# A change to a kernel

A Trainium2 kernel in Tile. Each change is traced through the code before it is run; then its result is given, and at the end why.

## The inputs

From the reference program:

~~~python
D_MODEL = 2048
BATCH = 1
SEQ = 512
DEPTH = 2
DEC_BATCH = 1
DEC_SEQ = 64
PAST_LEN = 128
CHUNK = 64
N_EVEN = (DEPTH + 1) // 2
N_ODD = DEPTH // 2
A_HEADS = 8
A_HEAD_DIM = 128
A_WIDTH = A_HEADS * A_HEAD_DIM
IDX_HEADS = 16
IDX_DIM = 64
IDX_W_SCALE = (IDX_HEADS * IDX_DIM) ** -0.5
TOPK_MAX = 256
A_QBLOCK = 32
N_BUCKETS = 32
MAX_DISTANCE = 128
B_HEAD_DIM = 64
B_WIDTH = D_MODEL
B_HEADS = B_WIDTH // B_HEAD_DIM
B_GROUPS = 4
B_HPG = B_HEADS // B_GROUPS
B_STATE = 128
CONV_W = 4
B_CONV_DIM = B_WIDTH + 2 * B_GROUPS * B_STATE
DT_MIN = 1e-3
DT_MAX = 1e-1
C_HEADS = 16
Q_LORA = 512
KV_LORA = 512
QK_NOPE = 128
QK_ROPE = 64
V_DIM = 128
C_WIDTH = C_HEADS * V_DIM
ROPE_THETA = 10000.0
MLA_SCALE = (QK_NOPE + QK_ROPE) ** -0.5
C_QBLOCK = 128
ALPHA = (2 * DEPTH) ** 0.25
BETA = (8 * DEPTH) ** -0.25
EPS = 1e-5
SPLIT0 = (A_WIDTH, A_WIDTH, A_WIDTH, A_WIDTH, IDX_HEADS * IDX_DIM, IDX_DIM, IDX_HEADS, B_WIDTH, B_CONV_DIM, B_HEADS)
W_IN0 = sum(SPLIT0)
~~~

The reference program's inputs, by name, type and shape:

~~~text
x_prompt: float32 [1, 512, 2048]
x_sample: float32 [1, 64, 2048]
cache_a_k: float32 [1, 1, 128, 8, 128]
cache_a_v: float32 [1, 1, 128, 8, 128]
cache_a_kidx: float32 [1, 1, 128, 64]
state_b_conv: float32 [1, 1, 3, 3072]
state_b_ssm: float32 [1, 1, 32, 64, 128]
cache_c_latent: float32 [1, 1, 128, 512]
cache_c_krope: float32 [1, 1, 128, 64]
t5_bias: float32 [32, 8]
w_in0: float32 [1, 2048, 10352]
w_out0: float32 [1, 3072, 2048]
conv_w: float32 [1, 4, 3072]
conv_b: float32 [1, 3072]
dt_bias: float32 [1, 32]
a_log: float32 [1, 32]
d_skip: float32 [1, 32]
ssm_norm_w: float32 [1, 2048]
ln0_g: float32 [1, 2048]
ln0_b: float32 [1, 2048]
w_in1: float32 [1, 2048, 3136]
q_norm_w: float32 [1, 512]
kv_norm_w: float32 [1, 512]
w_uq: float32 [1, 512, 3072]
w_ukv: float32 [1, 512, 4096]
w_out1: float32 [1, 2048, 2048]
ln1_g: float32 [1, 2048]
ln1_b: float32 [1, 2048]
~~~

## The kernel

This version passes the check below. Parts that the changes do not touch are left out, as marked.

~~~python
import math
from contextlib import ExitStack
import numpy as np
import concourse.bass as bass
import concourse.tile as tile
from concourse import mybir
from concourse._compat import with_exitstack
import concourse._compat as _compat
def _warn_once_fixed(msg, *args, **kwargs):
    kwargs.pop("level", None)
    pass
_compat.warn_once_per_call_stack = _warn_once_fixed
# ... lines 13 to 22 left out
OP = mybir.AluOpType
AX = mybir.AxisListType
PSUM = bass.MemoryType.PSUM
DRAM = bass.MemoryType.DRAM
T = 576
TP = 512
TS = 64
HALF = 288
# ... lines 31 to 45 left out
GC = G_D + 16
# ... lines 47 to 56 left out
def tile_step(ctx, tc, io, units, n_units):
    nc = tc.nc
    V, A, PL, PE, SP = nc.vector, nc.scalar, nc.gpsimd, nc.tensor, nc.sync
    gp = ctx.enter_context(tc.tile_pool(name="gp", bufs=1))
    wp = ctx.enter_context(tc.tile_pool(name="wp", bufs=4))
    xp = ctx.enter_context(tc.tile_pool(name="xp", bufs=1))
    sm = ctx.enter_context(tc.tile_pool(name="sm", bufs=4))
    pp = ctx.enter_context(tc.tile_pool(name="pp", bufs=2, space=PSUM))
    dp = ctx.enter_context(tc.tile_pool(name="dp", bufs=1, space=DRAM))
    mixs = dp.tile([24, 128, T], F32, name="mixs")
    ys = dp.tile([16, 128, T], F32, name="ys")
    gts = dp.tile([16, 128, T], F32, name="gts")
    gsc = dp.tile([8, 128, 640], F32, name="gsc")
# ... lines 70 to 87 stand in the diff
        lo = wp.tile([128, 1024], F32R, name="wlo", tag="wlo")
        parts = [(raw[:, :n], slice(0, n))] if not isinstance(raw, tuple) else [
            (r[:, :512], slice(512 * q, 512 * q + 512)) for q, r in enumerate(raw)]
        for r, c in parts:
            A.copy(hi[:, c], r)
            eng.tensor_sub(lo[:, c], r, hi[:, c].bitcast(F32))
        wts["hi", u], wts["lo", u] = hi, lo
        wts["raw", u] = None
    def w_extra(u, pool):
        w_load(u)
        raw = wts["raw", u]
        hi, lo = (pool.tile([128, 1024], F32R, name=f"x{i}{u}", tag=f"x{i + 2 * (u % 4)}") for i in range(2))
        A.copy(hi, raw)
        V.tensor_sub(lo, raw, hi.bitcast(F32))
# ... lines 102 to 108 stand in the diff
        raw, hi, lo = (wts[a, u] for a in ("raw", "hi", "lo"))
        if load:
            SP.dma_start(raw[:, c], dram_ap(io["wall"], units[u][0] + 256 * q, [[1024, 128], [1, 256]]))
        else:
            A.copy(hi[:, c], raw[:, c])
            V.tensor_sub(lo[:, c], raw[:, c], hi[:, c].bitcast(F32))
    def w_get(u):
        w_split(u)
        w_split(u + 1)
        return wts["hi", u], wts["lo", u]
    def w_ahead(u):
        w_split(u + 2)
        w_load(u + 3)
        w_load(u + 4)
    bg = []
    width = [2]
    def spawn(g):
        bg.append(g)
        return g
    def tick(n=1):
        for _ in range(n):
            for g in list(bg[:width[0]]):
                try:
                    next(g)
                except StopIteration:
                    bg.remove(g)
    def drain():
        while bg:
            tick()
    ucur = [0]
    def take():
        ucur[0] += 1
        return ucur[0] - 1
    def mm3(out, hi, lo, xh, xl, start, stop):
        for a, b, s in ((hi, xh, 0), (hi, xl, 1), (lo, xh, 2)):
            for hf in range(2):
                PE.matmul(out(hf), a, b(hf), start=start and s == 0, stop=stop and s == 2)
    def psd():
        return pp.tile([128, 2, 512], F32, name="pd", tag="d")
    def pss():
        return pp.tile([128, 512], F32, name="ps", tag="s")
    def pst():
        return pp.tile([128, 512], F32, name="pt", tag="t")
    def dense_block(mv, nk, post, m=128, mid=None):
        ps = psd()
        for u8 in range(nk // 8):
            u = take()
            hi, lo = w_get(u)
            if mid is not None and u8 == 1:
                mid()
            for q in range(2):
                for kk in range(4 * q, 4 * q + 4):
                    k = u8 * 8 + kk
                    xh, xl = mv(k)
                    mm3(lambda hf: ps[:m, hf, :HALF], hi[:, kk * 128:kk * 128 + m], lo[:, kk * 128:kk * 128 + m],
                        lambda hf: xh[:, hf * HALF:(hf + 1) * HALF], lambda hf: xl[:, hf * HALF:(hf + 1) * HALF],
                        k == 0, k == nk - 1)
                if q == 0:
                    w_ahead(u)
                else:
                    wts["hi", u] = wts["lo", u] = None
                if not (q == 1 and u8 == nk // 8 - 1):
                    tick()
        post(ps)
        tick()
    def dense_pair(mv, nk, posts, pre=None, every=2):
        pss_ = [psd(), psd()]
        for u8 in range(nk // 8):
            us = [take(), take()]
            ww = []
            for u in us:
                w_split(u)
                ww.append((wts["hi", u], wts["lo", u]))
            w_load(us[1] + 1)
            for kk in range(8):
# ... lines 184 to 186 left out
                xh, xl = mv(k)
                for ps, (hi, lo) in zip(pss_, ww):
                    mm3(lambda hf: ps[:, hf, :HALF], hi[:, kk * 128:kk * 128 + 128], lo[:, kk * 128:kk * 128 + 128],
                        lambda hf: xh[:, hf * HALF:(hf + 1) * HALF], lambda hf: xl[:, hf * HALF:(hf + 1) * HALF],
                        k == 0, k == nk - 1)
                if kk == 0:
                    w_split(us[1] + 1)
                    w_load(us[1] + 2)
                if (kk + 1) % every == 0 and k < nk - 1:
                    tick()
            for u in us:
                wts["hi", u] = wts["lo", u] = None
        for ps, post in zip(pss_, posts):
            post(ps)
            tick()
    def ev(ps):
        return ps[:, :, :HALF]
    def two(ap):
        return ap.rearrange("p (h n) -> p h n", h=2)
    cg = gp.tile([128, GC], F32, name="cg")
    ident = cg[:, G_ID:G_ID + 128]
    onecol = cg[:, G_ONE:G_ONE + 1]
    def stat_rows(srcs, count, ln, c0, n, outs, early=False, fill=()):
        tiles = [(c, min(128, c0 + n - c)) for c in range(c0, c0 + n, 128)]
        w = len(tiles)
        p = pst()
        for j, s in enumerate(srcs):
            for i, (c, m) in enumerate(tiles):
# ... lines 215 to 217 left out
        fill = list(fill)
        st = sm.tile([128, 6, 8], F32, name="st", tag="st", bufs=2)
        ns = len(srcs)
        V.tensor_scalar(st[:, 0:ns, 0:w], p[:, 0:16].rearrange("p (a b) -> p a b", b=8)[:, :ns, 0:w],
                        1.0 / count, None, op0=OP.mult)
        x, r, t = st[:, 5, 0:w], st[:, 3, 0:w], st[:, 4, 0:w]
        mean, nm = st[:, 0, 0:w], st[:, 2, 0:w]
        def spread(v, o):
            p1 = pss()
            p2 = pst() if n > 512 else None
            for i, (c, m) in enumerate(tiles):
                d = p1[:, c - c0:c - c0 + m] if i < 4 else p2[:, :m]
                PE.matmul(d, v[:, i:i + 1].to_broadcast([128, 128]), ident[:, 128 - m:], start=True, stop=True)
            k = min(n, 512)
            A.copy(o[:, c0:c0 + k], p1[:, :k])
            if n > 512:
                V.tensor_copy(o[:, c0 + 512:c0 + n], p2[:, :n - 512])
        if ln:
            V.tensor_scalar(nm, mean, -1.0, None, op0=OP.mult)
            V.tensor_mul(t, mean, mean)
            V.scalar_tensor_tensor(x, st[:, 1, 0:w], EPS, t, op0=OP.add, op1=OP.subtract)
        else:
            V.tensor_scalar(x, mean, EPS, None, op0=OP.add)
        V.tensor_scalar(t.bitcast(I32), x.bitcast(I32), 1, None, op0=OP.logical_shift_right)
        V.tensor_scalar(r.bitcast(I32), t.bitcast(I32), -1, 0x5f3759df, op0=OP.mult, op1=OP.add)
        for _ in range(3):
            V.scalar_tensor_tensor(t, r, -0.5, r, op0=OP.mult, op1=OP.mult)
# ... lines 245 to 249 left out
            V.scalar_tensor_tensor(r, t, 1.5, r, op0=OP.add, op1=OP.mult)
# ... lines 251 to 253 left out
        yield lambda d: [PE.matmul(d[:, c - c0:c - c0 + m], nm[:, i:i + 1].to_broadcast([128, 128]),
                                   ident[:, 128 - m:], start=False, stop=i == w - 1) for i, (c, m) in enumerate(tiles)]
# ... lines 256 to 262 left out
    def softmax_parts(big, npt, qk, vn, vs, out):
        S, PT = {}, {}
        for step in range(7):
# ... lines 266 to 268 left out
            if 0 <= j < 5:
                s = S.pop(j)
                p = pst()
                pt = big.tile([128, 512], F32, name="pt", tag="pt", bufs=npt)
                if j < 4:
                    for k in range(j + 1):
                        PE.transpose(p[:, k * 128:(k + 1) * 128], s[:, k * 128:(k + 1) * 128], ident)
                    A.copy(pt[:, 0:(j + 1) * 128], p[:, 0:(j + 1) * 128])
                else:
                    for a in range(2):
                        PE.transpose(p[:96, 128 * a:128 * a + 128], s[:, 96 * a:96 * a + 96], ident)
                    A.copy(pt[:96, 0:128].rearrange("p (a n) -> p a n", n=64),
# ... lines 281 to 283 left out
            if j >= 0:
                pt = PT.pop(j)
# ... lines 286 to 294 left out
    def normalise(s, n, rows_, nm, scale=1.0, src=None):
        sums = sm.tile([128, 2], F32, name="sums", tag="sums")
        A.activation(s[:rows_, :n], (s if src is None else src)[:rows_, :n], AF.Exp, bias=nm[:rows_], scale=scale,
                     accum_out=sums[:rows_, 0:1])
        V.reciprocal(sums[:rows_, 1:2], sums[:rows_, 0:1])
        V.tensor_scalar(s[:rows_, :n], s[:rows_, :n], sums[:rows_, 1:2], None, op0=OP.mult)
    fpool = [tc.alloc_tile_pool(name="fp", bufs=20)]
    lp = tc.alloc_tile_pool(name="lp", bufs=1, side="right")
    def f():
        return fpool[0].tile([128, 584], F32, name="f", tag="f")
    def fr():
        return fpool[0].tile([128, 584], F32R, name="fr", tag="f")
    xh = [xp.tile([128, T], F32R, name=f"xh{k}") for k in range(16)]
    xl = [xp.tile([128, T], F32R, name=f"xl{k}") for k in range(16)]
    cl = lp.tile([128, LC], F32, name="cl")
    xraw = {}
    def x_load(k):
        if k < 16:
            xraw[k] = f()
            SP.dma_start(xraw[k][:, :T], io["xT"][k])
    def x_split(k):
        r = xraw.pop(k)
        A.copy(xh[k], r[:, :T])
        V.tensor_sub(xl[k], r[:, :T], xh[k].bitcast(F32))
# ... lines 319 to 354 left out
        for src, n in ((ikp, 512), (iks, 192)):
# ... lines 356 to 362 left out
    def small_proj(b):
# ... lines 364 to 382 left out
        A.activation(z, z, AF.Exp, scale=-1.0)
        V.tensor_scalar(w, z, 2.0, None, op0=OP.add)
# ... lines 385 to 390 left out
        V.scalar_tensor_tensor(q, q, 1.0, z, op0=OP.add, op1=OP.mult)
        V.tensor_scalar(w, dtx, 0.0, None, op0=OP.max)
        V.scalar_tensor_tensor(dtn, q, 2.0, w, op0=OP.mult, op1=OP.add)
# ... lines 394 to 410 left out
        for a, m in enumerate((cen, tri)):
            p, p2 = pss(), pst()
# ... lines 413 to 464 left out
    def t5_prep():
# ... lines 466 to 476 left out
        for h in range(8):
            p, p2 = pss(), pst()
# ... lines 479 to 489 left out
    mvx = lambda k: (xh[k], xl[k])
    iqs = {}
    def post_iq(j):
        def post(ps):
            if j == 0:
                for i in (1, 2, 3):
                    W[i] = f()
            X_ = []
            for par in range(2):
                x = lp.tile([128, T], F32R, name="iqx", tag="RG"[par], bufs=2)
                a, b = (slice(0, 64), slice(64, 128))[::1 if par == 0 else -1]
                pv = ps[a, :, :HALF]
                A.copy(two(x[a]), pv)
                V.tensor_sub(two(x[b]), pv, two(x[a].bitcast(F32)))
                X_.append(x)
            spawn(idx_pair(j, X_))
            if j == 7:
                spawn(topk())
# ... lines 508 to 517 left out
    dense_pair(mvx, 16, [post_b0, post_iq(0)], pre=pre_x)
# ... lines 519 to 525 left out
    def post_conv(cb, key):
        def post(ps):
            raw = f()
            PL.memset(raw[:, 0:3], 0.0)
            PL.tensor_scalar(raw[:, 515:518], cl[:, L_ST + 3 * cb:L_ST + 3 * cb + 3], 1.0, None, op0=OP.mult)
            A.copy(raw[:, 3:291], ps[:, 0, 0:288])
            A.copy(raw[:, 291:515], ps[:, 1, 0:224])
            A.copy(raw[:, 518:582], ps[:, 1, 224:288])
            PL.tensor_scalar(bco[:, cb, 0, :], raw[:, 512:515], 1.0, None, op0=OP.mult)
            PL.tensor_scalar(bco[:, cb, 1, :], raw[:, 579:582], 1.0, None, op0=OP.mult)
            acc = f()
            a = acc[:, :579]
            w = lambda j: cw[:, 4 * cb + j:4 * cb + j + 1]
            V.tensor_scalar(a, raw[:, 0:579], w(0), cbias[:, cb:cb + 1], op0=OP.mult, op1=OP.add)
            for j in range(1, 4):
                V.scalar_tensor_tensor(a, raw[:, j:j + 579], w(j), a, op0=OP.mult, op1=OP.add)
            A.activation(raw[:, :579], a, AF.Tanh)
            V.scalar_tensor_tensor(raw[:, :579], raw[:, :579], 1.0, a, op0=OP.add, op1=OP.mult)
            X[key] = raw
# ... lines 545 to 548 left out
    def silu_from(ps, dst=None):
        zh, th = f(), f()
        A.activation(two(zh[:, :T]), ev(ps), AF.Copy, scale=0.5)
        A.activation(th[:, :T], zh[:, :T], AF.Tanh)
        V.scalar_tensor_tensor(zh[:, :T], th[:, :T], 1.0, zh[:, :T], op0=OP.add, op1=OP.mult)
        return zh
    def post_z(key):
        def post(ps):
            X[key] = silu_from(ps)
# ... lines 558 to 560 left out
    def ssd(g):
# ... lines 562 to 567 left out
        p, p2 = pss(), pst()
# ... lines 569 to 578 left out
        p, p2 = pss(), pst()
# ... lines 580 to 634 left out
        for j in range(4):
# ... lines 636 to 678 left out
            t1 = lp.tile([128, 448], F32, name="tmp", tag="tmp", bufs=2)
# ... lines 680 to 696 left out
        rb = f()
# ... lines 698 to 719 left out
    def post_a(kind, h):
        def post(ps):
            if kind == "g":
                ATT["g", h] = silu_from(ps)
                return
            t = f()
            A.copy(two(t[:, :T]), ev(ps))
            ATT[kind, h] = t
            if kind == "k":
                SP.dma_start(fo["ak"][h], t[:, :T])
            if kind == "v":
                SP.dma_start(fo["av"][h], t[:, :T])
        return post
    def attn_a(h, ap_):
# ... lines 734 to 748 left out
        p, p2 = pss(), pst()
# ... lines 750 to 752 left out
        def hl(n, tag, bufs=1):
            return [ap_.tile([128, n], F32R, name=tag, tag=tag + x, bufs=bufs) for x in "hl"]
# ... lines 755 to 785 left out
        for step in range(6):
# ... lines 787 to 789 left out
            if j >= 0:
                s = S.pop(j)
                p = pst()
                if j < 4:
# ... lines 794 to 797 left out
                    src = p[:, 0:128 * (j + 1)].rearrange("p (k n) -> p k n", n=128)
# ... lines 799 to 827 left out
    for kind, h in order[:-1]:
        dense_block(mvx, 16, post_a(kind, h))
        if kind == "v":
            if ap_ is None:
                drain()
                lp.release()
                ap_ = tc.alloc_tile_pool(name="apool", bufs=1, side="right", reuse_waits="tile")
            spawn(attn_a(h, ap_))
    ar = []
    arp = []
# ... lines 838 to 842 left out
    def pre_m(k):
        if k == 16:
            drain()
            for i in W:
                W[i] = None
            ap_.release()
            arp.append(tc.alloc_tile_pool(name="arp", bufs=1, side="right", reuse_waits="tile"))
            ar.extend(arp[0].tile([128, T if a < 8 else 704], F32R, name=f"ar{a}") for a in range(16))
# ... lines 851 to 853 left out
    def m_conv(k):
        m_load(k)
        r = mraw.pop(k)
        h, l = mvm(k)
        A.copy(h[:, :T], r[:, :T])
        V.tensor_sub(l[:, :T], r[:, :T], h[:, :T].bitcast(F32))
    def mvm(k):
        return (xh[k], xl[k]) if k < 16 else (ar[k - 16][:, :T], ar[k - 8][:, :T])
    Y, XR = {}, {}
    S12 = []
    def res_load(o, src, tile_=None):
        if o < 16 and o not in XR:
            XR[o] = f() if tile_ is None else tile_
            SP.dma_start(XR[o][:, :T], src[o])
            if src is ys:
                c = G_LN + 16 + o
                A.activation(XR[o][:, :T], XR[o][:, :T], AF.Identity, bias=cg[:, c:c + 1])
    def post_out(o, src):
        def post(ps, c=slice(0, T), eng=PL):
            if o not in Y:
                res_load(o, src)
                Y[o] = f()
            x, y = XR[o], Y[o]
            n = c.stop - c.start
            v = two if n == T else (lambda ap: ap)
            V.scalar_tensor_tensor(v(y[:, c]), v(x[:, c]), ALPHA, ev(ps) if n == T else ps, op0=OP.mult, op1=OP.add)
            if not S12:
                S12.extend([f(), f()])
                A.copy(S12[0][:, :T], y[:, :T])
                A.activation(S12[1][:, :T], y[:, :T], AF.Square)
            else:
                A.activation(x[:, c], y[:, c], AF.Square)
                eng.tensor_add(S12[0][:, c], S12[0][:, c], y[:, c])
                eng.tensor_add(S12[1][:, c], S12[1][:, c], x[:, c])
            if c.stop == T:
                XR[o] = None
            if 1 < o + 1 < 16:
                res_load(o + 1, src)
        return post
    LNR = []
    o_src = [io["xT"]]
    dense_block(mvx, 16, post_a("g", 7), mid=lambda: [m_conv(k) for k in range(4)])
    dense_pair(mvm, 24, [post_out(0, io["xT"]), post_out(1, io["xT"])], pre=pre_m, every=1)
    for o in range(2, 15):
        dense_block(mvm, 24, post_out(o, io["xT"]))
    ou = [take() for _ in range(3)]
    qu = [take() for _ in range(8)]
    for u in ou + qu[:1]:
        w_split(u)
    w_load(qu[1])
    w_load(qu[2])
    arp.append(tc.alloc_tile_pool(name="lnp", bufs=1, side="right", reuse_waits="tile"))
    LNR.extend(arp[1].tile([128, T], F32, name=f"lnr{j}") for j in range(2))
    cq = []
    with tc.manual_schedule():
        hc = [slice(0, HALF), slice(HALF, T)]
        po = [psd(), psd()]
        o15 = post_out(15, io["xT"])
        def out_half(hf, k0, k1):
            for k in range(k0, k1):
                w = slice(128 * (k % 8), 128 * (k % 8) + 128)
                hi, lo = wts["hi", ou[k // 8]], wts["lo", ou[k // 8]]
                mh, ml = mvm(k)
                for i, (m, x) in enumerate(((hi, mh), (hi, ml), (lo, mh))):
                    PE.matmul(po[hf][:, 0, :HALF], m[:, w], x[:, hc[hf]], start=(k == 0 and i == 0),
                              stop=(k == 23 and i == 2))
        def ext(e, eng):
            u = qu[4 + e]
            w_load(u)
            raw = wts["raw", u]
            for q in range(2):
                h, l, c = ar[4 * e + q][:, :512], ar[4 * e + 2 + q][:, :512], slice(512 * q, 512 * q + 512)
                A.copy(h, raw[:, c])
                eng.tensor_sub(l, raw[:, c], h.bitcast(F32))
            wts["raw", u] = None
            if e < 2:
                w_load(u + 2)
        def sub(o, hf):
            y = Y[o][:, hc[hf]]
            PL.tensor_add(y, y, LNR[1][:, hc[hf]])
        def scale(o, hf):
            y, c = Y[o][:, hc[hf]], G_LN + o
            V.scalar_tensor_tensor(y, y, cg[:, c:c + 1], LNR[0][:, hc[hf]], op0=OP.mult, op1=OP.mult)
            A.activation(xh[o][:, hc[hf]], y, AF.Identity, bias=cg[:, c + 16:c + 17])
        def rest(o, hf):
            c = G_LN + 16 + o
            V.scalar_tensor_tensor(xl[o][:, hc[hf]], Y[o][:, hc[hf]], cg[:, c:c + 1], xh[o][:, hc[hf]].bitcast(F32),
                                   op0=OP.add, op1=OP.subtract)
            if hf == 1:
                SP.dma_start(ys[o], Y[o][:, :T])
        def tiles_(o0, o1, hf, between={}):
            for o in range(o0, o1):
                scale(o, hf)
# ... lines 947 to 951 left out
        def release(us):
            for u in us:
                wts["hi", u] = wts["lo", u] = None
        LAG = 2
        pq = [psd(), psd()]
        def quad(s0, s1):
            for s in range(s0, s1):
                hf, i = divmod(s, 16 + LAG)
                for p in range(2):
# ... lines 961 to 963 left out
                    for b in (2 * p, 2 * p + 1):
                        out = pq[p][:, b % 2, :HALF]
                        if k < 8:
                            w = slice(128 * k, 128 * k + 128)
                            hi, lo = wts["hi", qu[b]][:, w], wts["lo", qu[b]][:, w]
                        else:
                            q, w = (k - 8) // 4, slice(128 * (k % 4), 128 * (k % 4) + 128)
                            hi, lo = ar[4 * b + q][:, w], ar[4 * b + 2 + q][:, w]
                        for j, (m, x) in enumerate(((hi, xh[k]), (hi, xl[k]), (lo, xh[k]))):
                            PE.matmul(out, m, x[:, hc[hf]], start=(k == 0 and j == 0), stop=(k == 15 and j == 2))
                    if k == 15:
                        for b in (2 * p, 2 * p + 1):
                            if hf == 0:
                                cq.append(f())
                            A.copy(cq[b][:, hc[hf]], pq[p][:, b % 2, :HALF])
        out_half(0, 0, 24)
        o15(po[0][:, 0, :HALF], hc[0], V)
        st = stat_rows(S12, 2048, True, 0, HALF, LNR, early=True)
# ... lines 982 to 985 left out
        w_split(qu[1])
        w_load(qu[3])
# ... lines 988 to 995 left out
        w_split(qu[2])
        w_load(qu[4])
# ... lines 998 to 1000 left out
        w_split(qu[3], PL)
        w_load(qu[5])
        sub(7, 0)
        o15(po[1][:, 0, :HALF], hc[1], PL)
        release(ou)
        fill = [lambda: scale(8, 0), lambda: scale(9, 0), lambda: rest(8, 0), lambda: scale(10, 0),
                lambda: rest(9, 0), lambda: scale(11, 0), lambda: rest(10, 0), lambda: rest(11, 0)]
        st = stat_rows(S12, 2048, True, HALF, HALF, LNR, early=True, fill=fill)
# ... lines 1009 to 1011 left out
        ext(0, PL)
# ... lines 1013 to 1027 left out
        w_load(nu)
        w_load(nu + 1)
        quad(9, 11)
        next(st)
        for o in range(16):
            sub(o, 1)
        quad(11, 12)
        tiles_(12, 16, 0)
        quad(12, 15)
        tiles_(0, 4, 1)
        quad(15, 20)
        for a in range(4, 16, 2):
            tiles_(a, a + 2, 1)
            quad(16 + a, 18 + a)
        release(qu[:4])
        w_split(nu)
# ... lines 1044 to 1061 stand in the diff
        s = f()
        A.activation(s[:, :T], ts_[0][:, :T], AF.Square)
        for j in range(1, 4):
            q = f()
            A.activation(q[:, :T], ts_[j][:, :T], AF.Square)
            PL.tensor_add(s[:, :T], s[:, :T], q[:, :T])
        yield
        yield
        rb = f()
        rg = stat_rows([s], 512, False, 0, T, [rb])
        next(rg)
        yield
        next(rg)
        yield
# ... lines 1076 to 1094 stand in the diff
            A.dma_start(dst[b:b + 32, :T], src[b + 32:b + 64, :T])
            A.dma_start(dst[b + 32:b + 64, :T], src[b:b + 32, :T])
    ropet = []
    def rope_load():
        for a in range(2):
            ropet.append(f())
            SP.dma_start(ropet[a][:, :T], io["rope"][:, a])
    def rope(t, sw, n):
        PL.tensor_mul(sw[:n, :T], sw[:n, :T], ropet[1][:n, :T])
        V.tensor_mul(t[:n, :T], t[:n, :T], ropet[0][:n, :T])
        V.tensor_add(t[:n, :T], t[:n, :T], sw[:n, :T])
    def post_kr(ps):
        t, sw = f(), f()
        A.copy(two(t[:64, :T]), ev(ps)[:64])
        swap_halves(sw, t, 64)
        spawn(finish_kr(t, sw))
    def finish_kr(t, sw):
        yield
        rope(t, sw, 64)
# ... lines 1114 to 1133 stand in the diff
    def half_unit(ps, hi, lo, base, mh, ml, n):
        for k in range(4):
            w = slice(base + 128 * k, base + 128 * k + 128)
            mm3(lambda hf: ps[:, hf, :n], hi[:, w], lo[:, w],
                lambda hf: mh[k][:, hf * n:(hf + 1) * n], lambda hf: ml[k][:, hf * n:(hf + 1) * n], k == 0, k == 3)
            if k == 1:
                tick()
    for p_ in range(8):
        if p_ % 2 == 0:
            u = take()
            hi, lo = w_get(u)
        ps = psd()
        half_unit(ps, hi, lo, 512 * (p_ % 2), cqh, cql, HALF)
# ... lines 1147 to 1149 left out
        A.copy(two(t[:, :T]), ev(ps))
# ... lines 1151 to 1154 left out
        tick()
    finish_qr(7, *turn)
    drain()
    ropet.clear()
    fpool[0].release()
    cp = tc.alloc_tile_pool(name="cp", bufs=2, reuse_waits="tile")
# ... lines 1161 to 1164 left out
    for d0, n, src in ((0, 512, krs[:, 0:512]), (512, 128, io["krp"]), (640, 64, krs[:, 512:576])):
        r = cp.tile([128, 512], F32, name="s", tag="s", bufs=2)
        SP.dma_start(r[0:64, :n], src)
        SP.dma_start(r[64:128, :n], src)
        A.copy(krh[:, d0:d0 + n], r[:, :n])
        V.tensor_sub(krl[:, d0:d0 + n], r[:, :n], krh[:, d0:d0 + n].bitcast(F32))
    def attn_c(h, knh, knl, qr, vn):
        par = h % 2
        vc = slice(128 * par, 128 * par + 128)
        g = cp.tile([128, T], F32, name="gate", tag="gate", bufs=1)
        SP.dma_start(g, gts[h])
        def qk(i):
# ... lines 1177 to 1179 left out
            qs, ks = slice(q0, q0 + r), slice(k0, k0 + n)
            PE.matmul(p[:r, :n], xh[h][:, qs], knh[:, ks], start=True, stop=False)
            PE.matmul(p[:r, :n], xh[h][:, qs], knl[:, ks], start=False, stop=False)
            PE.matmul(p[:r, :n], xl[h][:, qs], knh[:, ks], start=False, stop=False)
            PE.matmul(p[:r, :n], qr[:, qs], krh[:, ks], start=False, stop=False)
            PE.matmul(p[:r, :n], qr[:, qs], krl[:, ks], start=False, stop=True)
            if i < 4:
                V.memset(p[0:64, 128 * i + 64:128 * i + 128], NEG)
            nm = sm.tile([128, 2], F32, name="nmc", tag="nmc")
            V.tensor_reduce(nm[:r, 0:1], p[:r, :n], axis=AX.X, op=OP.max)
            V.tensor_scalar(nm[:r, 1:2], nm[:r, 0:1], -C_SCALE, None, op0=OP.mult)
            s = cp.tile([128, 512], F32, name="s", tag="s", bufs=2)
            normalise(s, n, r, nm[:, 1:2], scale=C_SCALE, src=p)
# ... lines 1193 to 1199 stand in the diff
                done[h] = 1
        for _ in softmax_parts(cp, 2, qk, lambda kt: vn[:, kt, vc],
                               lambda a: vn[:96, 4 + a, vc], out):
            yield
    def need(h):
        while h >= 0 and h not in done:
            tick()
    width[0] = 1
    for pr_ in range(8):
        u = take()
        hi, lo = w_get(u)
        for par in range(2):
            h = 2 * pr_ + par
            ps = psd()
            half_unit(ps, hi, lo, 512 * par, cqh, cql, HALF)
            A.copy(two(xh[h]), ev(ps))
            V.tensor_sub(two(xl[h]), ev(ps), two(xh[h].bitcast(F32)))
            if par == 0:
                w_ahead(u)
            tick()
# ... lines 1220 to 1222 left out
        for par in range(2):
            x = cp.tile([128, T], F32R, name="qrx", tag="qrx", bufs=4)
            a, b = (slice(0, 64), slice(64, 128))[::1 if par == 0 else -1]
            A.copy(x[a], t[a])
            V.tensor_sub(x[b], t[a], x[a].bitcast(F32))
            qrx.append(x)
        u = take()
        hi, lo = w_get(u)
        kns = []
        for par in range(2):
            ps = psd()
            half_unit(ps, hi, lo, 512 * par, lah, lal, 352)
# ... lines 1235 to 1237 left out
            A.copy(two(kh), ps[:, :, :352])
            V.tensor_sub(two(kl), ps[:, :, :352], two(kh.bitcast(F32)))
            kns.append((kh, kl))
            if par == 0:
                w_ahead(u)
            tick()
        u = take()
        hi, lo = w_get(u)
        need(2 * pr_ - 3)
        vn = cp.tile([128, 6, 256], F32, name="vn", tag="vn", bufs=2)
        for tt in range(3):
            ps = psd()
            for hf in range(2):
                c0, m = tok[2 * tt + hf]
                for k in range(4):
                    w = slice(256 * k, 256 * k + 256)
                    for s, (a, b) in enumerate(((lah, hi), (lal, hi), (lah, lo))):
# ... lines 1255 to 1258 left out
                if hf == 0:
                    tick()
            m = tok[2 * tt][1]
            A.copy(vn[:m, 2 * tt:2 * tt + 2], ps[:m, :, :256])
            tick()
        for par in range(2):
            spawn(attn_c(2 * pr_ + par, *kns[par], qrx[par], vn))
    def pre_o(k):
        need(k)
        if k == 15:
            drain()
            cp.release()
# ... lines 1271 to 1277 stand in the diff
    dense_pair(mvx, 16, [post_out(0, ys), post_out(1, ys)], pre=pre_o, every=1)
    for o in range(2, 12):
        dense_block(mvx, 16, post_out(o, ys))
        if o >= 8:
            w_extra(n_units - 12 + o, tp)
    us = []
    for b in range(4):
        us.append([take(), take()])
        for u in us[b]:
            w_split(u)
        res_load(12 + b, ys)
    LNR.extend(tp.tile([128, T], F32, name=f"lnr{j}") for j in range(2))
    with tc.manual_schedule():
        pb = [psd(), psd()]
        cut = 320
        hc = [slice(0, cut), slice(cut, T)]
        hn = [cut, T - cut]
        bank = [[pb[b % 2][:, b // 2, :n] for b in range(4)] for n in hn]
        posts = [post_out(12 + b, ys) for b in range(4)]
        def half(b, hf, k0=0, k1=16):
            c = hc[hf]
            for k in range(k0, k1):
                w = slice(128 * (k % 8), 128 * (k % 8) + 128)
                hi, lo = wts["hi", us[b][k // 8]], wts["lo", us[b][k // 8]]
                for i, (m, x) in enumerate(((hi, xh[k]), (hi, xl[k]), (lo, xh[k]))):
                    PE.matmul(bank[hf][b], m[:, w], x[:, c], start=(k == 0 and i == 0), stop=(k == 15 and i == 2))
        def sums(b, hf, eng):
            posts[b](bank[hf][b], hc[hf], eng)
        def fin(o, hf, eng):
# ... lines 1307 to 1309 left out
            if eng is A:
                A.activation(d, y, AF.Identity, scale=cg[:, j:j + 1], bias=cg[:, j + 16:j + 17])
            else:
                eng.tensor_scalar(d, y, cg[:, j:j + 1], cg[:, j + 16:j + 17], op0=OP.mult, op1=OP.add)
            if hf == 0:
                SP.dma_start(fo["y"][o, :, hc[0]], y)
            elif o == p:
                src = Y[p][:, cut - n:T].rearrange("p (a n) -> p a n", n=n)
                SP.dma_start(fo["y"][o - 1:o + 1, :, hc[1]].rearrange("a p n -> p a n"), src)
        def norm0(o):
            y = Y[o][:, hc[0]]
            eng = PL if o % 3 == 2 else V
# ... lines 1322 to 1353 left out
        def on_bank(i):
            PE.matmul(bank[1][i], ident, Y[on_pe[i]][:, c], start=True, stop=False)
            minus(bank[1][i])
# ... lines 1357 to 1360 left out
        for o in on_pl:
            PL.tensor_add(Y[o][:, c], Y[o][:, c], LNR[1][:, c])
        for o in range(16):
# ... lines 1364 to 1366 left out
            V.tensor_mul(y, bank[1][on_pe.index(o)] if o in on_pe else y, LNR[0][:, c])
            fin(o, 1, PL if o in (9, 12, 14) else A)
    fpool[0].release()
    tp.release()
# ... lines 1371 to 1373 left out
def _blk(w, cols):
    b = w[:, cols]
    if b.shape[1] < 128:
        b = np.concatenate([b, np.zeros((b.shape[0], 128 - b.shape[1]), b.dtype)], axis=1)
    return b.reshape(-1, 128, 128)
def _units_of(b):
    return [b[8 * i:8 * i + 8].transpose(1, 0, 2).reshape(128, 1024) for i in range(b.shape[0] // 8)]
def _pack_weights(w_in0, w_out0, w_in1, w_uq, w_ukv, w_out1):
    c = _COLS0
    r = lambda a, n=128: list(range(a, a + n))
    units = []
    def pair(b1, b2):
        for a, b in zip(_units_of(b1), _units_of(b2)):
            units.extend((a, b))
    b0 = _blk(w_in0, r(c["ik"], 64) + r(c["dt"], 32) + r(c["iw"], 16))
    pair(b0, _blk(w_in0, r(c["iq"])))
    for j in range(1, 8):
        units.extend(_units_of(_blk(w_in0, r(c["iq"] + 128 * j))))
    for g in range(4):
        xs = [c["x"] + 2048 + 128 * g, c["x"] + 2560 + 128 * g]
        xs += [c["x"] + 512 * g + 128 * j for j in range(4)] + [c["z"] + 512 * g + 128 * j for j in range(4)]
        for o in xs:
            units.extend(_units_of(_blk(w_in0, r(o))))
    order = []
    for h in range(7):
        order += [("q", h), ("k", h), ("v", h), ("g", h)]
    order = order[:-1] + [("q", 7), ("k", 7), ("v", 7), ("g", 6), ("g", 7)]
    for kind, h in order:
        units.extend(_units_of(_blk(w_in0, r(c[kind] + 128 * h))))
    wo = np.concatenate([w_out0[1024:], w_out0[:1024]], axis=0)
# ... lines 1404 to 1416 stand in the diff
        units.append(np.concatenate(qr[p:p + 2], axis=1))
    for p in range(8):
        hs = (2 * p, 2 * p + 1)
        units.append(np.concatenate([half(w_uq, r(192 * h)) for h in hs], axis=1))
        units.append(np.concatenate([half(w_ukv, r(256 * h)) for h in hs], axis=1))
        units.append(half(w_ukv, sum((r(256 * h + 128) for h in hs), [])))
    pair(_blk(w_out1, r(0)), _blk(w_out1, r(128)))
    for o in range(2, 16):
        units.extend(_units_of(_blk(w_out1, r(128 * o))))
    table, off = [], 0
    for u in units:
        table.append((off, u.shape[1]))
        off += u.size
    return np.concatenate([u.reshape(-1) for u in units]), table
# ... lines 1431 to 1434 left out
def _layout(i):
# ... lines 1436 to 1439 left out
    wall, table = _pack_weights(i["w_in0"][0], i["w_out0"][0], i["w_in1"][0], i["w_uq"][0], i["w_ukv"][0],
# ... lines 1441 to 1447 left out
    a["cg"] = np.concatenate([ident, vis, np.ones((128, 128), f32), col(i["ln0_g"][0]), col(i["ln0_b"][0]),
# ... lines 1449 to 1465 left out
    a["latp"] = i["cache_c_latent"][0, 0].T.reshape(4, 128, 128)
# ... lines 1467 to 1482 left out
    vp, vs = both(r["av"], (8, 128))
    ip, is_ = both(r["kidx"], (64,))
    bc = c(r["bconv"].transpose(2, 3, 1, 0)).reshape(2, 3, 3072)
    sm = c(r["ssm"].transpose(0, 2, 1)).reshape(2, 32, 64, 128)
    lp, ls = both(r["lat"], (512,))
    rp, rs = both(r["krope"], (64,))
    n = lambda a: a[None, None]
    return (yp[None], ys[None], n(kp), n(ks), n(vp), n(vs), n(ip), n(is_), n(bc[0]), n(bc[1]), n(sm[0]), n(sm[1]),
            n(lp), n(ls), n(rp), n(rs))
def kernel(**inputs):
    import concourse.bacc as _bacc
    import concourse.tile as _tile
# ... lines 1495 to 1501 stand in the diff
    with _tile.TileContext(nc, schedule_with_timeline_sim=True) as tc:
        tile_step(tc, io, table, len(table))
    r = _run(nc, [{f"in_{k}": v for k, v in arrays.items()}], core_ids=[0])
    return _unlayout({k: np.asarray(r.results[0][f"out_{k}"]) for k in _OUTS})
~~~

## The check

Each version is built for the chip and then run in the instruction-level simulator with its race detector on. The run must end, and the outputs must be finite and agree with the reference within bounds. A version can fail by a data race, a semaphore race, a deadlock, NaN or inf, wrong values, a read of memory that it has not written, or a refusal by the build. The simulator fills memory that was never written with NaN and refuses most reads of bytes that still belong to an earlier tile. Tile gives a tile its slot at its first write; tiles of one tag take their slots in the order in which the code first writes them, while other ready work may be reordered; a deadlock over slots is found when the kernel is built.

## Change 1, to the kernel above

~~~diff
--- before.py
+++ after.py
@@ -70,18 +70,30 @@
     rows = dp.tile([2, 32, T], F32, name="rows")
     krs = dp.tile([64, T], F32, name="krs")
     qrs = dp.tile([8, 128, T], F32, name="qrs")
+    lats = dp.tile([4, 128, T], F32, name="lats")
     wts = {}
     def w_load(u):
         if u >= n_units or ("raw", u) in wts:
             return
         off, n = units[u]
-        raw = wp.tile([128, 1024], F32, name="wraw", tag="wraw", bufs=2)
+        raw = wraw()
         SP.dma_start(raw[:, :n], dram_ap(io["wall"], off, [[n, 128], [1, n]]))
         wts["raw", u] = raw
+    def wraw():
+        return wp.tile([128, 1024], F32, name="wraw", tag="wraw", bufs=5)
+    whole = set()
+    def w_pieces(raw):
+        hi = wp.tile([128, 1024], F32R, name="whi", tag="whi")
+        lo = wp.tile([128, 1024], F32R, name="wlo", tag="wlo")
+        A.copy(hi, raw)
+        V.tensor_sub(lo, raw, hi.bitcast(F32))
+        return hi, lo
     def w_split(u, eng=V):
         if u >= n_units or ("hi", u) in wts:
             return
         w_load(u)
+        if u in whole:
+            return
         n = units[u][1]
         raw = wts["raw", u]
         hi = wp.tile([128, 1024], F32R, name="whi", tag="whi")
@@ -102,7 +114,7 @@
         wts["hi", u], wts["lo", u], wts["raw", u] = hi, lo, None
     def w_part(u, q, load):
         if ("raw", u) not in wts:
-            wts["raw", u] = wp.tile([128, 1024], F32, name="wraw", tag="wraw", bufs=2)
+            wts["raw", u] = wraw()
             wts["hi", u] = wp.tile([128, 1024], F32R, name="whi", tag="whi")
             wts["lo", u] = wp.tile([128, 1024], F32R, name="wlo", tag="wlo")
         c = slice(256 * q, 256 * q + 256)
@@ -1044,18 +1056,20 @@
         w_split(nu + 1)
         w_load(nu + 2)
         quad(32, 36)
-    CQ = {("q", j): cq[j] for j in range(4)}
+    CQ = {("kv", j): cq[j] for j in range(4)}
     S12.clear()
     Y.clear()
     LNR.clear()
-    arp.pop().release()
-    def post_c(kind, j):
+    while arp:
+        arp.pop().release()
+    ra = tc.alloc_tile_pool(name="ra", bufs=1, side="right", reuse_waits="tile")
+    cqh, cql = ([ra.tile([128, T], F32R, name=f"cq{x}{j}") for j in range(4)] for x in "hl")
+    def post_q(j):
         def post(ps):
-            t = f()
-            A.copy(two(t[:, :T]), ev(ps))
-            CQ[kind, j] = t
+            A.copy(two(cqh[j].bitcast(F32)), ev(ps))
+            CQ["q", j] = cqh[j].bitcast(F32)
             if j == 3:
-                spawn(c_norm(kind))
+                spawn(c_norm("q"))
         return post
     def c_norm(kind):
         ts_ = [CQ.pop((kind, j)) for j in range(4)]
@@ -1076,19 +1090,15 @@
         for j in range(4):
             t = ts_[j]
             c = (G_QN if kind == "q" else G_KVN) + j
-            V.scalar_tensor_tensor(t[:, :T], t[:, :T], cg[:, c:c + 1], rb[:, :T], op0=OP.mult, op1=OP.mult)
             if kind == "q":
-                h, l = ar[j], ar[4 + j]
-                A.copy(h[:, :T], t[:, :T])
-                V.tensor_sub(l[:, :T], t[:, :T], h[:, :T].bitcast(F32))
+                n_ = cql[j].bitcast(F32)
+                V.scalar_tensor_tensor(n_, t, cg[:, c:c + 1], rb[:, :T], op0=OP.mult, op1=OP.mult)
+                A.copy(cqh[j], n_)
+                V.tensor_sub(cql[j], n_, cqh[j].bitcast(F32))
             else:
+                V.scalar_tensor_tensor(t[:, :T], t[:, :T], cg[:, c:c + 1], rb[:, :T], op0=OP.mult, op1=OP.mult)
                 SP.dma_start(fo["lat"][j], t[:, :T])
-                h, l = ar[8 + j], ar[12 + j]
-                p = f()
-                SP.dma_start(p[:, 0:128], io["latp"][j])
-                for d0, d1, src in ((0, 512, t[:, 0:512]), (640, 704, t[:, 512:576]), (512, 640, p[:, 0:128])):
-                    A.copy(h[:, d0:d1], src)
-                    V.tensor_sub(l[:, d0:d1], src, h[:, d0:d1].bitcast(F32))
+                SP.dma_start(lats[j], t[:, :T])
             yield
     def swap_halves(dst, src, n):
         for b in range(0, n, 64):
@@ -1114,20 +1124,150 @@
         SP.dma_start(fo["krope"], t[:64, :T])
         SP.dma_start(krs, t[:64, :T])
         yield
-    def post_gate(j):
-        def post(ps):
-            g = silu_from(ps)
-            SP.dma_start(gts[j], g[:, :T])
-        return post
-    spawn(c_norm("q"))
-    for j in range(4):
-        if j == 3:
-            rope_load()
-        dense_block(mvx, 16, post_c("kv", j))
+    L_, R_ = slice(0, HALF), slice(HALF, T)
+    TT = {}
+    T1 = []
+    def sums_x(gt):
+        for k in range(8):
+            a, b = f(), f()
+            PL.tensor_add(a[:, :T], xh[k].bitcast(F32), xl[k].bitcast(F32))
+            PL.tensor_add(b[:, :T], xh[k + 8].bitcast(F32), xl[k + 8].bitcast(F32))
+            yield
+            if k % 2 == 0:
+                T1.append(f())
+            t1 = T1[k // 2][:, HALF * (k % 2):HALF * (k % 2) + HALF]
+            V.tensor_sub(t1, a[:, L_], a[:, R_])
+            V.tensor_sub(a[:, R_], a[:, R_], b[:, R_])
+            V.scalar_tensor_tensor(b[:, R_], t1, -1.0, b[:, R_], op0=OP.mult, op1=OP.subtract)
+            V.tensor_add(b[:, L_], b[:, L_], b[:, R_])
+            for n_, src in ((3, a[:, R_]), (2, b[:, R_]), (4, b[:, L_])):
+                h, l = (gt.tile([128, HALF], F32R, name=f"T{n_}{x}{k}") for x in "hl")
+                A.copy(h, src)
+                V.tensor_sub(l, src, h.bitcast(F32))
+                TT[n_, k] = h, l
+            yield
+    def place_t1(k):
+        t1 = T1[k // 2][:, HALF * (k % 2):HALF * (k % 2) + HALF]
+        A.copy(xh[k][:, R_], t1)
+        V.tensor_sub(xl[k][:, R_], t1, xh[k][:, R_].bitcast(F32))
+    X7 = [lambda k: (xh[k][:, L_], xl[k][:, L_]), lambda k: TT[3, k], lambda k: TT[2, k],
+          lambda k: (xh[k + 8][:, L_], xl[k + 8][:, L_]), lambda k: (xh[k][:, R_], xl[k][:, R_]),
+          lambda k: TT[4, k], lambda k: (xh[k + 8][:, R_], xl[k + 8][:, R_])]
+    def gates(n):
+        u0 = ucur[0]
+        W7, S1 = {}, {}
+        raw = lambda i, j: wts["raw", u0 + 4 * i + j]
+        def weights(m):
+            i, s = divmod(m, 7)
+            if i >= n:
+                w_split(u0 + 4 * n + s)
+                return
+            a21, a11, a22, a12 = (raw(i, j) for j in range(4))
+            if s == 0:
+                S1[i] = wraw()
+                W7[m] = w_pieces(a11)
+                PL.tensor_add(S1[i], a21, a22)
+                PL.tensor_add(a21, a21, a11)
+            elif s == 1:
+                W7[m] = w_pieces(a21)
+                wts["raw", u0 + 4 * i] = None
+            elif s == 2:
+                V.tensor_add(a11, S1[i], a11)
+                W7[m] = w_pieces(a11)
+            elif s == 3:
+                W7[m] = w_pieces(a12)
+                V.tensor_add(a12, a12, a11)
+            elif s == 4:
+                W7[m] = w_pieces(S1.pop(i))
+            elif s == 5:
+                W7[m] = w_pieces(a22)
+            else:
+                W7[m] = w_pieces(a12)
+        late = []
+        for m in range(7 * n):
+            i, s = divmod(m, 7)
+            for at, j in ((0, 0), (2, 1), (4, 2), (5, 3)):
+                if s == at:
+                    w_load(u0 + 4 * (i + 1) + j)
+            if m == 0:
+                weights(0)
+                weights(1)
+            weights(m + 2)
+            if s == 0:
+                p1, p2 = psd(), psd()
+                a, b, c, d = (p[:, h, :HALF] for p in (p1, p2) for h in range(2))
+                z0, z1 = f(), f()
+            if i == 0 and s < 4:
+                place_t1(2 * s)
+                place_t1(2 * s + 1)
+                if s == 3:
+                    T1.clear()
+            if s == 3:
+                for o, z in late:
+                    SP.dma_start(gts[o], z[:, :T])
+                late.clear()
+            hi, lo = W7.pop(m)
+            bank = (a, d, a, b, c, d, c)[s]
+            for k in range(8):
+                w = slice(128 * k, 128 * k + 128)
+                h, l = X7[s](k)
+                for j, (m_, x) in enumerate(((hi[:, w], h), (hi[:, w], l), (lo[:, w], h))):
+                    PE.matmul(bank, m_, x, start=s in (0, 1, 3, 4) and k + j == 0, stop=k == 7 and j == 2,
+                              skip_group_check=True)
+            if s == 0:
+                A.copy(z0[:, L_], a)
+            elif s == 2:
+                A.copy(z0[:, R_], a)
+                V.tensor_sub(z1[:, R_], d, z0[:, R_])
+            elif s == 3:
+                V.tensor_add(z0[:, L_], z0[:, L_], b)
+            elif s == 4:
+                V.tensor_sub(z1[:, R_], z1[:, R_], c)
+            elif s == 5:
+                V.tensor_sub(z1[:, L_], d, z0[:, R_])
+            elif s == 6:
+                V.tensor_add(z0[:, R_], z0[:, R_], c)
+            if s in (5, 6):
+                o, z = ((2 * i + 1, z1), (2 * i, z0))[s - 5]
+                th = f()
+                A.activation(th[:, :T], z[:, :T], AF.Tanh, scale=0.5)
+                V.scalar_tensor_tensor(z[:, :T], th[:, :T], 1.0, z[:, :T], op0=OP.add, op1=OP.mult)
+                late.append((o, z))
+            tick()
+        for o, z in late:
+            SP.dma_start(gts[o], z[:, :T])
+        ucur[0] += 4 * n
+    spawn(c_norm("kv"))
+    rope_load()
     dense_block(mvx, 16, post_kr, m=64)
-    for j in range(16):
-        dense_block(mvx, 16, post_gate(j))
-    cqh, cql, lah, lal = ar[0:4], ar[4:8], ar[8:12], ar[12:16]
+    dense_block(mvx, 16, post_q(0))
+    drain()
+    ropet.clear()
+    fpool[0].release()
+    fpool[0] = tc.alloc_tile_pool(name="fs", bufs=10, reuse_waits="tile")
+    gt = tc.alloc_tile_pool(name="gt", bufs=1, side="right", reuse_waits="tile")
+    spawn(sums_x(gt))
+    whole.update(range(ucur[0] + 6, ucur[0] + 6 + 32))
+    for j in range(1, 4):
+        dense_block(mvx, 16, post_q(j))
+    while len(TT) < 24:
+        tick()
+    gates(8)
+    gt.release()
+    rope_load()
+    rl = tc.alloc_tile_pool(name="rl", bufs=1, side="right", reuse_waits="tile")
+    lah, lal = ([rl.tile([128, 704], F32R, name=f"la{x}{j}") for j in range(4)] for x in "hl")
+    def lat_split():
+        for j in range(4):
+            t, p = f(), f()
+            SP.dma_start(t[:, :T], lats[j])
+            SP.dma_start(p[:, 0:128], io["latp"][j])
+            yield
+            h, l = lah[j], lal[j]
+            for d0, d1, src in ((0, 512, t[:, 0:512]), (640, 704, t[:, 512:576]), (512, 640, p[:, 0:128])):
+                A.copy(h[:, d0:d1], src)
+                V.tensor_sub(l[:, d0:d1], src, h[:, d0:d1].bitcast(F32))
+    spawn(lat_split())
     def finish_qr(p_, t, sw):
         rope(t, sw, 128)
         SP.dma_start(qrs[p_], t[:, :T])
@@ -1193,7 +1333,7 @@
             return s
         def out(j, o):
             c = slice(128 * j, 128 * j + 128) if j < 4 else slice(512, 576)
-            V.tensor_mul(g[:, c], o, g[:, c])
+            V.scalar_tensor_tensor(g[:, c], o, 0.5, g[:, c], op0=OP.mult, op1=OP.mult)
             if j == 4:
                 A.copy(xh[h], g)
                 V.tensor_sub(xl[h], g, xh[h].bitcast(F32))
@@ -1271,7 +1411,8 @@
             fpool[0] = tc.alloc_tile_pool(name="fq", bufs=22, reuse_waits="tile")
     XR.clear()
     o_src[0] = ys
-    arp[0].release()
+    rl.release()
+    ra.release()
     tp = tc.alloc_tile_pool(name="tp", bufs=1, side="right", reuse_waits="tile")
     for o in range(2):
         res_load(o, ys, tp.tile([128, 1024], F32, name=f"xr{o}", tag=f"x{o}"))
@@ -1404,13 +1545,14 @@
     pair(_blk(wo, r(0)), _blk(wo, r(128)))
     for o in range(2, 16):
         units.extend(_units_of(_blk(wo, r(128 * o))))
-    four = [_units_of(_blk(w_in1, r(128 * o))) for o in range(4)]
+    four = [_units_of(_blk(w_in1, r(128 * o))) for o in range(4, 8)]
     units.extend(four[o][a] for a in range(2) for o in range(4))
-    for o in range(4, 8):
+    units.extend(_units_of(_blk(w_in1, r(1024, 64))))
+    for o in range(4):
         units.extend(_units_of(_blk(w_in1, r(128 * o))))
-    units.extend(_units_of(_blk(w_in1, r(1024, 64))))
-    for o in range(16):
-        units.extend(_units_of(_blk(w_in1, r(1088 + 128 * o))))
+    for o in range(0, 16, 2):
+        (a11, a12), (a21, a22) = (_units_of(_blk(w_in1, r(1088 + 128 * (o + e)))) for e in range(2))
+        units.extend((a21, a11, a22, a12))
     half = lambda w, cols: w[:, cols].reshape(4, 128, -1).transpose(1, 0, 2).reshape(128, -1)
     qr = [half(w_uq, sum((r(192 * h + 128, 64) for h in (2 * p, 2 * p + 1)), [])) for p in range(8)]
     for p in range(0, 8, 2):
@@ -1495,7 +1637,7 @@
     from concourse import mybir as _mybir
     from concourse.bass_utils import run_bass_kernel_spmd as _run
     arrays, table = _layout({k: np.asarray(v) for k, v in inputs.items()})
-    nc = _bacc.Bacc("TRN2", target_bir_lowering=False, num_devices=1)
+    nc = _bacc.Bacc("TRN2", target_bir_lowering=False, num_devices=1, dynamic_dma_scratch_size=1024)
     io = {k: nc.dram_tensor(f"in_{k}", v.shape, _mybir.dt.from_np(v.dtype), kind="ExternalInput").ap()
           for k, v in arrays.items()}
     io["o"] = {k: nc.dram_tensor(f"out_{k}", s, F32, kind="ExternalOutput").ap() for k, s in _OUTS.items()}
~~~

### Trace

1. The diff, hunk by hunk.
 - Adds DRAM tile `lats`; tag `wraw` goes from 2 to 5 slots; adds `whole`, `w_pieces`, and an early return in `w_split`.
 - `w_part` uses `wraw()`.
 - `CQ` from `cq` is now "kv"; `arp` is emptied; pool `ra` holds `cqh`/`cql`; `post_q` replaces `post_c`.
 - `c_norm`: q is worked in `cql`, kv goes to `lats`.
 - Gates become a seven-product scheme (`sums_x`, `place_t1`, `gates`), with pools `fs` (10), `gt`, `rl`.
 - `attn_c.out` gains a factor 0.5.
 - `rl` and `ra` are released before `tp`.
 - Unit order in `_pack_weights` changes.
 - DMA scratch becomes 1024.

2. Unit order. Let the first unit after `qu` be N. The pack puts kv blocks 4..7 in `four`, then key-rope (2 units), q blocks 0..3 (8 units), and 32 gate units. The consumers are `quad` into "kv", `post_kr` on N, N+1, `post_q(0)` on N+2, N+3, and `post_q(1..3)` on N+4..N+9. At `whole.update(range(ucur[0] + 6, ...))` the counter is N+4, so `whole` is N+10..N+41. Has one of those been split already? The last `w_ahead` of q block 0 has u = N+3: it splits N+5 and loads N+6 and N+7. None is in the range. The counts agree.

3. Algebra. With A the weights, and B11, B12, B21, B22 being low-k left, low-k right, high-k left, high-k right, `sums_x` gives t1 = B11-B12, T3 = B12-B22, T2 = B12-B11-B22, T4 = B21+T2. The products are A11·B11 (a), (A21+A11)·T3 (d), (A11+A21+A22)·T2 (a), A12·B21 (b), (A21+A22)·t1 (c), A22·T4 (d), (A11+A12+A21+A22)·B22 (c).
 - z0 left = a after s=0, plus b: A11·B11+A12·B21.
 - z0 right = a after s=2, plus c: A11·B12+A12·B22.
 - z1 right = d after s=1, minus z0 right as it stands at s=2, minus c at s=4: A21·B12+A22·B22.
 - z1 left = d after s=5, minus z0 right before its s=6 addition: A21·B11+A22·B21.
 All four are right. The tanh form without its half yields twice the SiLU, and `out` multiplies by 0.5.

4. PSUM. `start=s in (0, 1, 3, 4) and k + j == 0` opens a, d, b, c once each. Does a start clear the bits of another open sum? The Trainium skill, on PSUM, says the clear covers one 2 KiB bank over the written quadrants. `psd` is [128, 2, 512] fp32, so its two halves are separate banks, and a to d are four banks. Steps s=2, 5, 6 add onto bits left set. The copies between are reads of written columns and leave the bits as they are. This closes.

5. x halves. `place_t1` overwrites `xh[k][:, R_]` for k 0..7 during s=0..3 of i=0. Before that, `while len(TT) < 24: tick()` finishes `sums_x` in trace order, and s=0 reads only `L_`. The first reader of t1 is s=4. `xh[k+8][:, R_]` is unaltered for s=6. This closes.

6. `c_norm("q")`: `n_` is written into `cql[j]` through an F32 view, `cqh[j]` is copied from it, then `cql[j]` is rewritten as the remainder. Every source is written before it is read: `post_q` wrote `cqh[j]`, the sums read it, and `t` is that same view. For kv, `lats[j]` is stored before `lat_split` loads it, through a tracked DRAM tile. This closes.

7. Space. Growth in `wp` is 3 × 4096 = 12288 bytes; the scratch cut is 15360 bytes if it counts per partition. In the gate phase: `wp` 53248, `xp` 73728, `fs` 10 × 2336 = 23360, `ra` 18432, `gt` 48 × 1152 = 55296, sum 224064. The active 229376 less 1024 is 228352, leaving about 4,100 for `gp` and `sm`. The width `GC` and some `sm` tiles are left out, so the total cannot be formed.

8. The `wraw` ring of 5, at entry to `gates`. The last `post_q(3)` unit is u = N+9. While u = N+8, `w_ahead` takes N+10 (load only, being in `whole`), N+11, N+12. While u = N+9, `w_load(u + 4)` takes N+13. Earlier raw tiles have their last reads in their splits and can free. Now four raw tiles are held, with u0 = N+10: a21 = N+10, a11 = N+11, a22 = N+12, a12 = N+13.

9. First trip, m = 0, i = 0, s = 0. The loop over `((0, 0), (2, 1), (4, 2), (5, 3))` comes first, and `if s == at: w_load(u0 + 4 * (i + 1) + j)` loads u0+4 = N+14. Was N+14 loaded before? `w_ahead(N+9)` stopped at N+13, so this is a new tile with a DMA write: the fifth slot. Then `weights(0)` runs `S1[i] = wraw()`, whose first write is `PL.tensor_add(S1[i], a21, a22)`: a sixth tile.

10. Which of the five can free before that write?
 - a21: the later `PL.tensor_add(a21, a21, a11)` writes what the S1 add reads, so it must follow the S1 add; `w_pieces(a21)` follows that.
 - a11: `V.tensor_add(a11, S1[i], a11)` reads S1.
 - a12: `V.tensor_add(a12, a12, a11)` takes the a11 that holds S1, and the last product reads the result.
 - a22: it is read by the S1 add itself, and again by `w_pieces(a22)` at s=5. That writes a `whi` tile after the one of `w_pieces(S1.pop(i))` at s=4, and tiles of one tag are first written in code order.
 - N+14: it is read only by the weights of i=1, whose `whi` tiles come later still.
 Each release therefore needs S1 written first, and S1 needs a release.

11. Could the scheduler put S1 ahead of the N+14 load? Both carry tag `wraw`, and first writes of one tag keep code order; the load stands before `weights(0)`. The four earlier raws are also inputs to the group and stand ahead. No reordering escapes.

12. Is the count merely pessimistic, since later trips work? Middle trip i=3: at s=5, `weights` for i=4, s=0 is called. By then a21, a11, S1, a22, a12 of i=3 have had last reads in `weights` calls for s=1, 3, 4, 5, 6, made at or before m's s=4. Live are four raws of i=4 plus S1: five. At the next s=0, a21 of i=4 had its last read in the call at the previous s=6, so a21 of i=5 fits: five again. On the last group, i=7, the s=0 load takes the `w_uq` unit after the gates, in the same place. Only the opening trip breaks the pattern, because there `weights(0)` and `weights(1)` run after the load instead of before it. Six live against five slots stands.

13. Remaining places. The psd tag holds p1 and p2 in its two slots; the next pair waits on reads already issued, so no cycle there. `fs` with 10 slots carries four T1 tiles, two z pairs and a `th`, with T1 cleared at s=3. `W7` keeps at most three units of the four `whi`/`wlo` slots: the current one and two ahead.

14. Weighing. The algebra, banks and unit order hold. The space total is open, since `GC` and parts of `sm` are unseen. The slot cycle on `wraw` in the first trip of `gates` holds on every schedule and is found when slots are assigned. The forecast is a deadlock over slots, found by the build.

Verdict before the run: it deadlocks (chance of passing: 5 in 100).

### Result

The version deadlocked.

~~~text
DeadlockException: Deadlock detected!
Tile wraw_17459 (needed by I-17464, InstTensorTensor from kernel.py::1169) is waiting for a slot of tag 'wraw' (without tag= or offset=, a tile's tag is its name) of pool 'wp' (bufs=5); all of that tag's slots are held by wraw_17107, wraw_17182, wraw_17254, wraw_17325, wraw_17457.
If the tiles on a line above must be live at the same time, raise bufs= for their tag or give some of them another tag.
  line 1644, in kernel: with _tile.TileContext(nc, schedule_with_timeline_sim=True) as tc:
~~~

## Trying a fix

Steps 9 to 11 found it: `wraw_17459`, first written by I-17464, a tensor-tensor, fits S1; the five holders fit four opening raws and N+14, likely `wraw_17457`. The opening `weights(0)` and `weights(1)` must precede that prefetch, as later trips do; a sixth slot costs space.

~~~diff
--- before.py
+++ after.py
@@ -1185,4 +1185,6 @@
                 W7[m] = w_pieces(a12)
         late = []
+        weights(0)
+        weights(1)
         for m in range(7 * n):
             i, s = divmod(m, 7)
@@ -1190,7 +1192,4 @@
                 if s == at:
                     w_load(u0 + 4 * (i + 1) + j)
-            if m == 0:
-                weights(0)
-                weights(1)
             weights(m + 2)
             if s == 0:
~~~

S1 now takes the fifth slot, and `w_pieces(a21)` gives a21 its last read before N+14 needs a slot; every trip then has at most five live raws. No bytes are added. The first three `whi` and `wlo` pieces still come in the same order and fit four slots. What remains is a fault that the deadlock hid, in the seven products, the `fs` ring or the later phases, whose left-out lines cannot be checked. Chance of passing: 83 in 100.

The patched version was refused by the build.

~~~text
DOES NOT COMPILE: [INTERNAL_ERROR] [NCC_INLA001] Unhandled exception with message: === BIR verification failed ===
Reason: Instruction output is consumed by FP32r matmult I-19331 but is not rounded to FP32r
Instruction: I-16916
Opcode: TensorCopy
Instruction Source: (TensorCopy: I-16916)Source Kernel "kernel:"File "kernel.py",line 1069
Output index: 0
Argument AP:
Access Pattern: [[576,128],[1,576]]
Offset: 0
Memory Location: {cqh0_16624}@SB<0,210912>(128x2304)#Internal DebugInfo: <cqh0_16624||[128, 576]>
[cut]
~~~

### A second try, on top of the first

The first try's deadlock is gone; another fault that it hid now shows. The build refuses I-16916, a write of `cqh0_16624` over [128, 576], because matmult I-19331 consumes that tile as FP32r and the write does not round. It is the `A.copy` in `post_q`: `cqh[j].bitcast(F32)` makes the output plain fp32, and the rounded `A.copy(cqh[j], n_)` that follows does not excuse it. `n_ = cql[j].bitcast(F32)` has the same slip. The repair must keep unrounded values out of tiles that matmuls read, in a tight space. A float32 tile under tag `cqh{j}` can hold the raw block and hand its slot on, as `f()` and `fr()` share tag `f`. `n_` must outlive the first write of `cql[j]`, so it takes an `f()` tile.

~~~diff
--- before.py
+++ after.py
@@ -1064,9 +1064,10 @@
         arp.pop().release()
     ra = tc.alloc_tile_pool(name="ra", bufs=1, side="right", reuse_waits="tile")
-    cqh, cql = ([ra.tile([128, T], F32R, name=f"cq{x}{j}") for j in range(4)] for x in "hl")
+    cqr = [ra.tile([128, T], F32, name=f"cqr{j}", tag=f"cqh{j}") for j in range(4)]
+    cqh, cql = ([ra.tile([128, T], F32R, name=f"cq{x}{j}", tag=f"cq{x}{j}") for j in range(4)] for x in "hl")
     def post_q(j):
         def post(ps):
-            A.copy(two(cqh[j].bitcast(F32)), ev(ps))
-            CQ["q", j] = cqh[j].bitcast(F32)
+            A.copy(two(cqr[j]), ev(ps))
+            CQ["q", j] = cqr[j]
             if j == 3:
                 spawn(c_norm("q"))
@@ -1092,5 +1093,5 @@
             c = (G_QN if kind == "q" else G_KVN) + j
             if kind == "q":
-                n_ = cql[j].bitcast(F32)
+                n_ = f()[:, :T]
                 V.scalar_tensor_tensor(n_, t, cg[:, c:c + 1], rb[:, :T], op0=OP.mult, op1=OP.mult)
                 A.copy(cqh[j], n_)
~~~

Every printed write to `cqh` and `cql` is now F32R. The raw tile's last read is the product into `n_`, ahead of the first write of `cqh[j]`, so the shared slot turns over without a cycle and no bytes are added. The `fs` ring gains one short tile per j: four T1 tiles, `rb`, `n_`, `z0` and `z1` make eight of ten. A later fault in the products or an unseen line remains possible. Chance of passing: 82 in 100.

The patched version passed the check.

The run confirms that the patch clears the build and gives correct results in the simulator; the patched version was not run on a chip. The slot cycle is cured: the order of the seven products stays, and `weights(0)` and `weights(1)` merely precede the prefetch. The second patch leaves the arithmetic as it was: in code order the FP32r matmults read the same rounded pieces before it and after it. It only meets the build's check, by holding raw q and the product `n_` in F32 tiles. Given up is the in-place q work, which now borrows an `fs` slot. The message named only the `cqh` write; the `n_` edit was not tested alone.

## Why change 1 failed

The first rule: a tile gets its slot at its first write, and first writes of one tag keep code order, so a prefetch written ahead of a scratch tile may not take the last slot when each holder's release waits for that scratch. Before the change no `wraw` tile held a sum of others: each unit was split by itself into `hi` and `lo`, so its raw tile could free without another of that tag.

The second fault is apart from the first. The build's verifier asks that a TensorCopy's output in a tile consumed by an FP32r matmult be rounded, and it refused an earlier unrounded write although a rounded copy overwrites it before use in code order. The rule comes from its message. Before the change the fp32 values of q stood in `f()` tiles, and of q `ar` received only the rounded `A.copy` and `V.tensor_sub`.

On a chip. The build stops while the instructions are being ordered, so no program exists and nothing reaches a chip.

The trace in hindsight. Steps 8 to 11 decided the first fault, and the run of the first try bears them out: with `weights(0)` and `weights(1)` ahead of the loads, the slot deadlock is gone. Step 8 dates two loads too late: `w_load(u + 4)` had already taken N+10 at u = N+6 and N+11 at u = N+7. The four raw tiles held at the entry are the same.

Step 12's count for the later trips holds: the patched version keeps their order and passes with five slots.

Step 6's "This closes" went too far. Its order of writes and reads is right, but it did not ask whether plain fp32 may be written into a tile that an FP32r matmult consumes; the second run showed that the build refuses it for the `A.copy` in `post_q`.

Step 7 left the space total open; the patched version fits, with the pool sizes unchanged.

To carry over. When a change keeps a scratch tile and prefetched tiles under one tag, count the first trip separately, with the tiles loaded before the loop, and, where no holder can free before the scratch tile is written, check that its first write comes before the prefetch that takes the last slot. When a tile feeds FP32r matmults, check its earlier writes through an F32 view too.
